# A change to a kernel

A Trainium2 kernel in raw Bass. Each change is traced through the code before it is run; then its result is given, and at the end why.

## The inputs

From the reference program:

~~~python
D_MODEL = 1024
BATCH = 1
SEQ = 512
DEPTH = 2
HEAD_DIM = 64
N_HEADS_A = D_MODEL // (2 * HEAD_DIM)
N_KV_GROUPS = 2
HEADS_PER_GROUP = N_HEADS_A // N_KV_GROUPS
A_WIDTH = N_HEADS_A * HEAD_DIM
KV_WIDTH = N_KV_GROUPS * HEAD_DIM
ROPE_DIM = HEAD_DIM // 4
ROPE_THETA = 500000.0
CMP_BLOCK = 32
CMP_STRIDE = 16
CMP_HIDDEN = 2 * HEAD_DIM
SEL_BLOCK = 64
SEL_TOPK = 16
WINDOW = 512
Q_CHUNK = 128
N_BRANCH = 3
CONV_WIDTH = 3
B_WIDTH = D_MODEL - A_WIDTH
P_IN = A_WIDTH + 6 * KV_WIDTH + N_BRANCH * N_HEADS_A + 3 * B_WIDTH
POOL_WINDOWS = (2, 4, 8, 16)
POOL_GROUP = D_MODEL // len(POOL_WINDOWS)
D_FF = 2816
N_EVEN = (DEPTH + 1) // 2
N_ODD = DEPTH // 2
EPS = 1e-6
NEG = -1e30
kernel_name = 'hybrid_nsa_shortconv_pool_macaron'
_drawn_inputs = setup_inputs
def setup_inputs(seed: int = 0) -> dict:
    key = jax.random.key(seed)
    ks = jax.random.split(key, 20)
    f32 = jnp.float32
    def nrm(k, shape, fan_in):
        return jax.random.normal(k, shape, f32) * (fan_in ** -0.5)
    def gain(k, shape):
        return 1.0 + 0.02 * jax.random.normal(k, shape, f32)
    x = jax.random.normal(ks[0], (BATCH, SEQ, D_MODEL), f32)
    positions = jnp.broadcast_to(jnp.arange(SEQ, dtype=jnp.int32), (BATCH, SEQ))
    return {
        'x': x,
        'positions': positions,
        'ffn_norm': gain(ks[1], (DEPTH, 2, D_MODEL)),
        'ffn_w_gate': nrm(ks[2], (DEPTH, 2, D_MODEL, D_FF), D_MODEL),
        'ffn_w_up': nrm(ks[3], (DEPTH, 2, D_MODEL, D_FF), D_MODEL),
        'ffn_w_down': nrm(ks[4], (DEPTH, 2, D_FF, D_MODEL), D_FF),
        'mix_norm': gain(ks[5], (DEPTH, D_MODEL)),
        'hyb_w_in': nrm(ks[6], (N_EVEN, D_MODEL, P_IN), D_MODEL),
        'hyb_q_norm': gain(ks[7], (N_EVEN, HEAD_DIM)),
        'hyb_k_norm': gain(ks[8], (N_EVEN, N_BRANCH, HEAD_DIM)),
        'hyb_cmp_pos': 0.02 * jax.random.normal(ks[9], (N_EVEN, 2, CMP_BLOCK, HEAD_DIM), f32),
        'hyb_cmp_w1': nrm(ks[10], (N_EVEN, 2, CMP_BLOCK * HEAD_DIM, CMP_HIDDEN), CMP_BLOCK * HEAD_DIM),
        'hyb_cmp_w2': nrm(ks[11], (N_EVEN, 2, CMP_HIDDEN, HEAD_DIM), CMP_HIDDEN),
        'hyb_conv_w': nrm(ks[12], (N_EVEN, CONV_WIDTH, B_WIDTH), CONV_WIDTH),
        'hyb_w_out': nrm(ks[13], (N_EVEN, A_WIDTH + B_WIDTH, D_MODEL), A_WIDTH + B_WIDTH),
        'pool_w': nrm(ks[14], (N_ODD, len(POOL_WINDOWS), POOL_GROUP, POOL_GROUP), POOL_GROUP),
        'pool_scale': 0.5 + 0.05 * jax.random.normal(ks[15], (N_ODD, D_MODEL), f32),
    }
def setup_inputs(seed=0):
    import zlib
    import numpy as np
    out = dict(_drawn_inputs(seed))
    spreads = {}
    factors = {'ffn_norm': 3.444,
     'hyb_q_norm': 8.0,
     'hyb_k_norm': 8.0,
     'hyb_cmp_pos': 8.0,
     'pool_scale': 8.0}
    for name, (base, spread) in spreads.items():
        noise = np.random.default_rng([zlib.crc32(name.encode()), seed]).standard_normal(out[name].shape)
        drawn = base * np.exp(spread * noise) if base else spread * noise
        out[name] = jnp.asarray(drawn.astype(out[name].dtype))
    for name, factor in factors.items():
        out[name] = (out[name] * factor).astype(out[name].dtype)
    return out
~~~

## The kernel

This version passes the check below. Parts that the changes do not touch are left out, as marked.

~~~python
from contextlib import ExitStack
import numpy as np
import concourse.bass as bass
from concourse import mybir
F32 = mybir.dt.float32
F32R = mybir.dt.float32r
BF16 = mybir.dt.bfloat16
I32 = mybir.dt.int32
ALU = mybir.AluOpType
ACT = mybir.ActivationFunctionType
AX_X = mybir.AxisListType.X
P = 128
T = 512
D = 1024
KD = D // P
F = 2816
KF = F // P
KH2 = KF // 2
DH = 64
HEADS = 8
NQ = 4
# ... lines 22 to 31 left out
FIRST, LAST = 2, KF // 2 - 1
STEPS = LAST - FIRST + 1
# ... lines 34 to 37 left out
WP = KD * P
UNITS = 8 + FORMS * STEPS + 2 * HALVES + KD
U_FFN = {0: 0}
U_MIX = U_FFN[0] + UNITS
U_LOOP = U_MIX + 6
U_OUT = U_LOOP + 16
U_FFN[1] = U_OUT + KD
U_FFN[2] = U_FFN[1] + UNITS
U_TAIL = U_FFN[2] + UNITS - 2
U_GROUP = (U_TAIL + 1, U_TAIL + 3, U_TAIL + 4, U_TAIL + 5)
U_FFN[3] = U_TAIL + 6
U_END = U_FFN[3] + UNITS
BLOCKS = [KD] * U_END
# ... lines 51 to 58 stand in the diff
    return u_form(ffn, FIRST + h, FORMS + i)
def u_last(ffn, d):
    return u_form(ffn, LAST, FORMS + d) + (ffn == 2 and d == KD - 1)
FORM_OF = {u_form(ffn, s, m): (ffn, s, m) for ffn in range(4) for s in range(FIRST, LAST + 1) for m in range(FORMS)}
HALF_OF = {u_half(ffn, h, i): (ffn, h, i) for ffn in range(4) for h in range(HALVES) for i in range(2)}
LAST_OF = {u_last(ffn, d): (ffn, d) for ffn in range(4) for d in range(KD)}
MADE_AS = {3: 1, 4: 2, 2: 3, 5: 4}
def step_landed_by(ffn, s):
    each = 64 * len(range(FIRST + (s - FIRST) % 2, LAST + 1, 2)) + 32
# ... lines 68 to 70 left out
def last_landed_by(ffn, d):
    return step_landed_by(ffn, LAST - 1 if d < 4 else LAST) + 32
# ... lines 73 to 80 stand in the diff
        BLOCKS[u_last(ffn, d)] = TAIL_TILES
for n in U_GROUP:
    BLOCKS[n] = 4
for u in range(4):
    DMAS[U_LOOP + 4 * u] = 2
for u in range(KD):
    DMAS[U_OUT + u] = 3
def landed_by(n):
    return 16 * sum(DMAS[m] for m in range(n + 1) if SLOT[m] == SLOT[n])
# ... lines 90 to 96 left out
STATS = ["x0", "x1", "ks", "kw", "q0", "q1", "q2", "kc", "q3", "x2", "x3", "x4", "x5"]
# ... lines 98 to 101 left out
R_FFN, R_MIX, R_PSC, R_CONV, R_QN, R_KN, R_POS, N_ROWS = 0, 32, 48, 56, 68, 69, 72, 104
# ... lines 103 to 133 left out
        for at, many in ((0, w), (N_BAND, counts)):
# ... lines 135 to 145 left out
def at_least(eng, sem, value):
    if isinstance(value, int) and value <= 0:
        return
    eng.wait_ge(sem, value)
def build(nc, A, out):
    with ExitStack() as ctx:
        def sb(name, shape, dt=F32, where=ctx):
            return where.enter_context(nc.sbuf_tensor(name, shape, dt))
        def sem(name):
            return ctx.enter_context(nc.semaphore(name))
# ... lines 156 to 163 left out
        out_rows = sb("out_rows", [P, NQ, D])
# ... lines 165 to 173 left out
        rstd = sb("rstd", [P, T])
# ... lines 175 to 194 left out
                turn_hi = sb("turn_hi", [P, KD * T], F32R, turn_ctx)
# ... lines 196 to 235 left out
        ps_stat = ctx.enter_context(nc.psum_tensor("ps_stat", [P, T], F32))
        ps_aux = ctx.enter_context(nc.psum_tensor("ps_aux", [P, T], F32))
        raw_landed = [sem(f"raw_landed{i}") for i in range(4)]
# ... lines 239 to 254 left out
        hi_ready = sem("hi_ready")
        lo_ready = sem("lo_ready")
        unit_done = sem("unit_done")
# ... lines 258 to 267 left out
        stat_done = sem("stat_done")
        ms_ready = sem("ms_ready")
        root_ready = sem("root_ready")
# ... lines 271 to 282 left out
        end_copied = [sem(f"end_copied{h}") for h in range(2)]
# ... lines 284 to 334 left out
        out_stored = sem("out_stored")
# ... lines 336 to 351 left out
        turn_lo_ready = sem("turn_lo_ready")
# ... lines 353 to 440 left out
        def _(sp):
# ... lines 442 to 445 left out
            def load(n, i, *parts):
                at_least(sp, lo_ready, n - 3 + 4 * i)
                for dst, src in parts:
                    sp.dma_start(dst, src).then_inc(raw_landed[SLOT[n]], 16)
# ... lines 450 to 458 left out
            def load_step(ffn, s):
                if s == FIRST:
# ... lines 461 to 466 left out
                    elif ffn == 2:
                        sp.wait_ge(lo_ready, U_FFN[2])
                    else:
                        sp.wait_ge(x_ready, KD * 6)
                elif s == FIRST + 1:
                    sp.wait_ge(lo_ready, U_FFN[ffn] + 8)
                else:
                    sp.wait_ge(lo_ready, u_form(ffn, s - 2, 6) + 1)
# ... lines 475 to 481 left out
            def load_half(ffn, h):
                if h:
                    sp.wait_ge(lo_ready, u_half(ffn, h - 1, 1) + 1)
# ... lines 485 to 491 left out
            def load_last(ffn, half):
                sp.wait_ge(lo_ready, u_form(ffn, LAST - 1 + half, 6) + 1)
                w = A["ffn_w_down"][ffn // 2, ffn % 2][:, half * 4 * P:(half + 1) * 4 * P]
                each = TAIL_TILES // 2
                for part_ in range(2):
                    f = 2 * HALVES + part_ * each
                    sp.dma_start(last_at(half)[:, part_ * each * 4 * P:(part_ + 1) * each * 4 * P].rearrange("p (k c) -> p k c", k=each),
                                 blocks_of(w[f * P:(f + each) * P, :])).then_inc(step_landed[(LAST - 1 + half - FIRST) % 2], 16)
# ... lines 500 to 535 left out
            def load_bands():
                sp.wait_ge(unit_done, U_OUT + KD)
# ... lines 538 to 542 left out
                             A["consts"][:, early + BAND_AT[3]:early + N_BAND]).then_inc(band_landed, 16)
            load_ffn(0)
# ... lines 545 to 550 stand in the diff
                sp.dma_start(w1_raw[:, u // 2, u % 2, :].rearrange("p (k f) -> p k f", f=P),
                             blocks_of(w1)).then_inc(w1_landed[u // 2], 16)
            with sp.Fori(0, 4) as i:
# ... lines 554 to 570 left out
            load_ffn(3)
            for first, end in OUT_PARTS:
# ... lines 573 to 582 stand in the diff
            mm = nc.tensor.matmul
            def three(bank, hi, lo, x_hi, x_lo, first, last, **kw):
# ... lines 585 to 587 left out
            def stat(index, weights, source, cols_=T):
                at_least(pe, ms_ready, index)
                mm(ps_stat[:, 0:cols_], weights, source, start=True, stop=True).then_inc(stat_done, 1)
            def total_stat(version):
                pe.wait_ge(ss_lo_ready, SUMS_OF[version])
                at_least(pe, ms_ready, STATS.index(f"x{version}"))
                mm(ps_stat[:, :], ones_r[:, :], ss_parts[:, 0, :], start=True, stop=False)
                mm(ps_stat[:, :], ones_r[:, :], ss_parts[:, 1, :], start=False, stop=True).then_inc(stat_done, 1)
            def high_first(bank, n, tiles, x_hi, x_lo, k0, first):
                pe.wait_ge(hi_ready, n + 1)
# ... lines 598 to 601 left out
                pe.wait_ge(lo_ready, n + 1)
                for k in tiles:
                    mm(bank, weight(w_lo, n, k * P, (k + 1) * P), tile_of(x_hi, k0 + k), start=False, stop=False)
            def first_unit():
                for place, k in enumerate(FIRST_ORDER):
# ... lines 607 to 612 left out
                    if place == 0:
                        pe.wait_ge(hi_ready, 1)
# ... lines 615 to 617 left out
                    if place == 0:
                        pe.wait_ge(lo_ready, 1)
# ... lines 620 to 626 stand in the diff
                    if version is not None:
# ... lines 628 to 631 left out
                last_mm.then_inc(unit_done, 1)
            def up(ffn, version, i, peeled):
                for u in range(4):
                    n, f = U_FFN[ffn] + 4 * i + u, 2 * i + u // 2
                    at_least(pe, up_scaled if u % 2 else gate_scaled, 4 * ffn + f - 1)
# ... lines 637 to 654 left out
            def first_pair(n):
                pe.wait_ge(lo_ready, n + 2)
# ... lines 657 to 664 left out
                for m in range(2):
# ... lines 666 to 669 left out
                    last_mm.then_inc(unit_done, 1)
            def spread_rstd():
# ... lines 672 to 675 left out
                last_mm.then_inc(stat_done, 1)
# ... lines 677 to 680 left out
            def leave(d):
                pe.wait_ge(x_ready, KD * 6 + d + 1)
                at_least(pe, out_copied, d - 3)
                for q in range(NQ):
                    t = nc.tensor.transpose(ps_s[:, d % 4, q * P:(q + 1) * P], x_t[:, d * T + q * P:d * T + (q + 1) * P],
                                            ident)
                t.then_inc(out_turned, 1)
# ... lines 688 to 702 left out
            def mix_group(g):
                pe.wait_ge(lo_ready, U_GROUP[g] + 1)
# ... lines 705 to 708 left out
                last_mm.then_inc(unit_done, 1)
            def form(ffn, s, m):
# ... lines 711 to 730 left out
                pe.wait_ge(lo_ready, n + 1)
# ... lines 732 to 743 left out
                last_mm.then_inc(unit_done, 1)
            def half_round(ffn, h):
# ... lines 746 to 748 left out
                else:
                    pe.wait_ge(turn_lo_ready, q_of(ffn, 2 * r + 1) + 1)
                for i in range(2):
# ... lines 752 to 754 left out
                    pe.wait_ge(lo_ready, n + 1)
# ... lines 756 to 760 left out
                    last_mm.then_inc(unit_done, 1)
            def last_round(ffn, version_out):
                c = ffn
                def blocks(d, tiles):
                    n = u_last(ffn, d)
# ... lines 766 to 770 left out
                pe.wait_ge(turn_lo_ready, q_of(ffn, LAST))
                for d in range(2):
                    pe.wait_ge(part_added, 4 * HALVES * (c + 1) - 2)
                    pe.wait_ge(lo_ready, u_last(ffn, d) + 1)
                    blocks(d, range(TAIL_TILES - 2))
                pe.wait_ge(turn_lo_ready, q_of(ffn, LAST) + 1)
                for d in range(2):
                    blocks(d, range(TAIL_TILES - 2, TAIL_TILES)).then_inc(unit_done, 1)
                for d in range(2, KD):
                    pe.wait_ge(x_ready, KD * version_out + d - 1)
                    pe.wait_ge(lo_ready, u_last(ffn, d) + 1)
# ... lines 782 to 789 stand in the diff
                    if ffn == 3:
                        leave(d - 2)
                    if ffn == 2 and d >= KD - 2:
                        mix_group(d - KD + 2)
            def run_ffn(ffn, version, version_out):
                up(ffn, version, 0, True)
                up(ffn, version, 1, False)
                for s in range(FIRST, LAST + 1):
                    for m in range(FORMS):
                        form(ffn, s, m)
                    if s < LAST:
# ... lines 801 to 820 left out
            def project(n, i, p, **kw):
                at_least(pe, proj_scaled, p - 3 + 4 * i)
# ... lines 823 to 825 left out
            def head_stat(name, tile, i=0):
                pe.wait_ge(head_sq, head_tiles(name) + i)
                pe.wait_ge(ms_ready, STATS.index(name) + i)
                mm(ps_stat[:, :], block_ones, tile, start=True, stop=True).then_inc(stat_done, 1)
# ... lines 830 to 864 left out
            project(U_MIX, 0, 0, version=1)
            project(U_MIX + 1, 0, 1, midway=(2, lambda: total_stat(1)))
            project(U_MIX + 2, 0, 2)
            head_stat("ks", sq[:, :])
            project(U_MIX + 3, 0, 3)
            head_stat("kw", sq[:, :])
            project(U_MIX + 4, 0, 4)
            project(U_MIX + 5, 0, 5)
# ... lines 873 to 877 left out
            def project_four(b, i, extra=None, fresh=False):
                for u in range(4):
# ... lines 880 to 885 left out
                        extra[1]()
# ... lines 887 to 893 stand in the diff
            for c in range(2):
# ... lines 895 to 897 left out
            def kc_stat():
                pe.wait_ge(head_sq, head_tiles("kc"))
                pe.wait_ge(ms_ready, STATS.index("kc"))
                mm(ps_stat[:, 0:2 * NCP], block_ones, kcm[:, 0, :], start=True, stop=True).then_inc(stat_done, 1)
# ... lines 902 to 908 left out
            def scores(j, s):
# ... lines 910 to 914 left out
                at_least(pe, exp_done, 8 * j + s - 1)
# ... lines 916 to 923 left out
            def scores_c(j):
                at_least(pe, c_pt_ready, j)
                mm(ps_stat[:, 0:2 * NQ * NCP].rearrange("p (c g n) -> p c g n", c=NQ, g=2), ident_b[:, :],
                   mask_b[:, P:P + NQ * NCP].rearrange("p (c n) -> p c n", c=NQ).unsqueeze(2).to_broadcast([P, NQ, 2, NCP]),
                   start=True, stop=False)
                for c in range(NQ):
                    last_mm = mm(ps_stat[:, c * 2 * NCP:(c + 1) * 2 * NCP], qf[:, j * T + c * P:j * T + (c + 1) * P],
# ... lines 931 to 1000 left out
            def from_conv(d):
# ... lines 1002 to 1006 left out
                pe.wait_ge(lo_ready, n + 1)
# ... lines 1008 to 1010 left out
            def from_attention(d):
# ... lines 1012 to 1016 left out
                last_mm.then_inc(unit_done, 1)
# ... lines 1018 to 1028 left out
            def token_sums():
# ... lines 1030 to 1032 left out
                last_mm.then_inc(stat_done, 1)
# ... lines 1034 to 1048 left out
            pe.wait_ge(lo_ready, U_GROUP[2] + 1)
# ... lines 1050 to 1056 left out
            pe.wait_ge(lo_ready, U_GROUP[3] + 1)
# ... lines 1058 to 1063 left out
            mix(2, NQ - 1, 1).then_inc(unit_done, 1)
            mix(3, NQ - 1, 0)
            pe.wait_ge(xg_lo_ready, KD * XG_OF[4] + 8)
            for b in range(NQ):
                mix(3, b, 1).then_inc(z_done if b < NQ - 1 else unit_done, 1)
# ... lines 1069 to 1072 left out
        @block.scalar
        def _(act):
# ... lines 1075 to 1081 stand in the diff
                        act.wait_ge(s_made, 4 * q_of(ffn, s) + MADE_AS[m])
                    else:
                        act.wait_ge(step_landed[(s - FIRST) % 2], step_landed_by(ffn, s))
                elif n in HALF_OF:
                    act.wait_ge(half_landed, half_landed_by(*HALF_OF[n][:2]))
                elif n in LAST_OF:
                    ffn, d = LAST_OF[n]
                    act.wait_ge(step_landed[(LAST - 1 + d // 4 - FIRST) % 2], last_landed_by(ffn, d))
# ... lines 1090 to 1096 stand in the diff
                nc.scalar.activation(tile_of(xg_hi, d), tile_of(x_t, d), ACT.Copy,
                                     scale=cols[:, bass.ds(gain + d, 1)]).then_inc(xg_hi_ready, 1)
            def take_x(version, d, gain, odd=None):
                at_least(act, ss_step, KD * version + d - 1)
# ... lines 1101 to 1105 left out
            def sums_high(version):
                act.wait_ge(ss_step, KD * (version + 1))
                copy(ss_parts[:, 0, :], ss[:, :]).then_inc(ss_hi_ready, 1)
            def root(name, width, cols_=T, i=0):
                index = STATS.index(name) + i
                act.wait_ge(stat_done, index + 1)
                at_least(act, root_ready, index)
                query = name[0] == "q"
                nc.scalar.activation(ms[:, 0:cols_], ps_stat[:, 0:cols_], ACT.Sqrt, scale=1.0 if query else 1.0 / width,
                                     bias=eps_q_col if query else eps_col[:, :]).then_inc(ms_ready, 1)
            def scale_x(ffn, c, gain):
                x = x_t[:, :].rearrange("p (h k c) -> p h k c", h=2, k=4)
                for h in range(2):
                    for k in range(2):
                        at = gain + 4 * h + 2 * c + k
                        last = nc.scalar.activation(scaled_x(c)[:, h, k, :], x[:, h, 2 * c + k, :], ACT.Copy,
                                                    scale=cols[:, at:at + 1])
                last.then_inc(x_scaled, 1)
# ... lines 1124 to 1126 left out
            def first_pairs(ffn):
                n, f = U_FFN[ffn], 4 * ffn
                def silu(u):
                    act.wait_ge(gate_scaled, f + u + 1)
                    nc.scalar.activation(work[:, u % 2, :], work[:, u % 2, :], ACT.Silu).then_inc(silu_ready, 1)
# ... lines 1132 to 1142 stand in the diff
                high(1)
                split(n + 7)
                silu(2)
# ... lines 1146 to 1148 left out
                silu(3)
# ... lines 1150 to 1154 left out
            def pair_high(ffn, s):
                at = turn_at(2 * s)
                act.wait_ge(pair_product, q_of(ffn, s) + 1)
                copy(turn_hi[:, at:at + 2 * T], work[:, :, :].rearrange("p a t -> p (a t)")).then_inc(turn_hi_ready, 1)
            def snapshot(ffn, s, m, dst):
                act.wait_ge(unit_done, u_form(ffn, s, m) + 1)
                copy(dst, ps_s[:, s % 2 + 2 * (m == 3), :].rearrange("p (m c) -> p m c", m=2)).then_inc(snapped, 1)
            def step(ffn, s):
# ... lines 1163 to 1178 left out
                if s < LAST:
                    split(n + 9)
                    pair_of_silu(q)
                    pair_high(ffn, s)
                    split(n + 10)
                if ffn == 0 and s == LAST - 2:
                    rope_tables()
# ... lines 1186 to 1196 stand in the diff
                act.wait_ge(x_landed[NQ * h + q], 16)
# ... lines 1198 to 1200 left out
            def first_high(d):
# ... lines 1202 to 1205 left out
                nc.scalar.activation(tile_of(xg_hi, d), turned_banks[d] if d else tile_of(x_t, 0), ACT.Copy,
                                     scale=cols[:, R_FFN + d:R_FFN + d + 1]).then_inc(xg_hi_ready, 1)
            def first_root():
                for q in range(1, NQ):
                    square_tokens(1, q)
                act.wait_ge(ss_step, KD)
# ... lines 1212 to 1233 stand in the diff
                last_round(ffn, version_out, gain)
# ... lines 1235 to 1246 left out
            act.dma_start(rows[R_FFN:R_MIX, :], A["ffn_norm"].rearrange("l h (k p) -> (l h k) p", p=P)).then_inc(gains_landed, 16)
# ... lines 1248 to 1261 left out
            def square(name, dst, src, i=0):
                act.wait_ge(stat_done, STATS.index(name) + i)
# ... lines 1264 to 1341 left out
                        convolved_high(i, work2[:, :])
# ... lines 1343 to 1349 stand in the diff
                c = s % 4
# ... lines 1351 to 1360 left out
            def take_c(j):
                act.wait_ge(c_pt_done, j + 1)
                copy(ptc[0:2 * NCP, :], ps_stat[0:2 * NCP, :]).then_inc(c_pt_ready, 1)
# ... lines 1364 to 1399 left out
            for d in range(KD):
                split(U_OUT + d + 2)
                take_x(2, d, R_FFN + 8)
            run_ffn(1, 2, 3, R_FFN + 16)
# ... lines 1404 to 1407 left out
            def pooled(d):
# ... lines 1409 to 1417 stand in the diff
            act.wait_ge(ss_step, KD * 4 + KD - 2)
# ... lines 1419 to 1421 left out
            act.wait_ge(stat_done, STATS.index("x4") + 1)
            nc.scalar.activation(root_t, ps_aux[:, 0:NQ], ACT.Sqrt, scale=1.0 / D, bias=eps_col[:, :]).then_inc(ms_ready, 1)
            act.wait_ge(root_ready, STATS.index("x4") + 1)
            for b in (0, 2):
                scale_tokens(0, b)
            split(U_FFN[3])
# ... lines 1428 to 1430 left out
            split(U_FFN[3] + 1)
            for d in range(KD):
                pooled(d)
# ... lines 1434 to 1439 stand in the diff
            stt = nc.vector.scalar_tensor_tensor
            ts = nc.vector.tensor_scalar
            steps = [0]
            def then(ins):
                steps[0] += 1
# ... lines 1445 to 1451 stand in the diff
            def sums_low(version):
                dve.wait_ge(ss_hi_ready, SUMS_OF[version])
                tt(ss_parts[:, 1, :], ss[:, :], f32(ss_parts[:, 0, :]), ALU.subtract).then_inc(ss_lo_ready, 1)
            def invert(name, dst, cols_=T, i=0):
                if name[0] != "x":
                    at_least(dve, gained, head_tiles(name) - 1 + i)
                dve.wait_ge(ms_ready, STATS.index(name) + i + 1)
                nc.vector.reciprocal(dst, ms[:, 0:cols_]).then_inc(root_ready, 1)
# ... lines 1460 to 1463 left out
            def leave(d):
                dve.wait_ge(out_turned, d + 1)
                nc.vector.tensor_copy(out_rows[:, :, d * P:(d + 1) * P],
                                      ps_s[:, d % 4, :].rearrange("p (q f) -> p q f", q=NQ)).then_inc(out_copied, 1)
            def x_forms(ffn, c):
                i = 2 * ffn + c
                dve.wait_ge(x_scaled, i + 1)
                if c:
                    dve.wait_ge(t_made, i)
                x, t = scaled_x(c), differences(c)
                b11, b12, b21, b22 = x[:, 0, :, H:T], x[:, 0, :, 0:H], x[:, 1, :, H:T], x[:, 1, :, 0:H]
                tt(t[:, 0, :, :], b12, b11, ALU.subtract).then_inc(t_step, 1)
                tt(t[:, 2, :, :], b22, b12, ALU.subtract)
                dve.wait_ge(t_step, 2 * i + 1)
                tt(t[:, 1, :, :], b22, t[:, 0, :, :], ALU.subtract).then_inc(t_step, 1)
                dve.wait_ge(t_step, 2 * i + 2)
                tt(t[:, 3, :, :], b21, t[:, 1, :, :], ALU.subtract).then_inc(t_made, 1)
# ... lines 1481 to 1484 left out
            def sum_1(ffn, s):
                dve.wait_ge(step_landed[(s - FIRST) % 2], step_landed_by(ffn, s))
                dve.wait_ge(lo_ready, u_form(ffn, s - 1, 3) + 1 if s > FIRST else U_FFN[ffn] + 8)
# ... lines 1488 to 1492 left out
            def sum_2(ffn, s):
                dve.wait_ge(lo_ready, u_form(ffn, s, 0) + 1)
# ... lines 1495 to 1497 left out
            def sum_4(ffn, s):
                dve.wait_ge(lo_ready, u_form(ffn, s, 1) + 1)
# ... lines 1500 to 1502 left out
            def first_pairs(ffn, version):
                n, f = U_FFN[ffn], 4 * ffn
                def gate_of(u):
                    dve.wait_ge(unit_done, n + 2 * u + 1)
                    dve.wait_ge(root_ready, STATS.index(f"x{version}") + 1)
                    tt(work[:, u % 2, :], ps_s[:, u % 2, :], rstd[:, :], ALU.mult).then_inc(gate_scaled, 1)
                def up_of(u):
                    dve.wait_ge(unit_done, n + 2 * u + 2)
                    tt(work2[:, :], ps_s[:, 2 + u % 2, :], rstd[:, :], ALU.mult).then_inc(up_scaled, 1)
# ... lines 1512 to 1515 left out
                    tt(a, a, work2[:, :], ALU.mult).then_inc(a_ready, 1)
# ... lines 1517 to 1526 stand in the diff
                    angles()
                x_forms_low(ffn, 0)
                low_of(0)
                gate_of(1)
                up_of(1)
# ... lines 1532 to 1536 left out
                gate_of(2)
                sum_1(ffn, FIRST)
                sum_3(ffn, FIRST)
                up_of(2)
# ... lines 1541 to 1544 left out
                gate_of(3)
                split(n + 9)
                sum_4(ffn, FIRST)
                up_of(3)
# ... lines 1549 to 1553 left out
            def rstd_of(first, *shape):
                ap = rstd[:, first:first + H]
# ... lines 1556 to 1558 left out
            def add_to(ffn, s, m, dst):
                dve.wait_ge(unit_done, u_form(ffn, s, m) + 1)
                dve.wait_ge(snapped, 3 * q_of(ffn, s) + {1: 1, 4: 3, 5: 2}[m])
                tt(dst, in_halves(ps_s[:, s % 2 + 2 * (m != 4), :]), dst, ALU.add).then_inc(added, 1)
            def scale_last(ffn, s):
                dve.wait_ge(unit_done, u_form(ffn, s, 6) + 1)
# ... lines 1565 to 1570 left out
            def pair_low(ffn, s):
                at = turn_at(2 * s)
                dve.wait_ge(turn_hi_ready, q_of(ffn, s) + 1)
                tt(turn_lo[:, at:at + 2 * T], work[:, :, :].rearrange("p a t -> p (a t)"), f32(turn_hi[:, at:at + 2 * T]),
                   ALU.subtract).then_inc(turn_lo_ready, 1)
            def add_half(ffn, h, i):
                before = 4 * HALVES * ffn + KD * (h // 2 - 1) + h % 2 * 4 + 2 * i
                dve.wait_ge(unit_done, u_half(ffn, h, i) + 1)
# ... lines 1579 to 1583 left out
            def step(ffn, s):
# ... lines 1585 to 1595 left out
                if s < LAST:
                    sum_1(ffn, s + 1)
                split(n + 6)
                if s < LAST:
# ... lines 1600 to 1608 left out
                if s < LAST:
# ... lines 1610 to 1612 left out
                    pair_low(ffn, s)
                    add_half(ffn, s - FIRST, 0)
                    split(n + 10)
# ... lines 1616 to 1634 stand in the diff
                dve.wait_ge(part_added, 4 * HALVES * (ffn + 1) - KD + d + 1)
# ... lines 1636 to 1640 left out
            def end_low():
                dve.wait_ge(end_turned, 2)
                nc.vector.tensor_copy(out_rows[:, 2:4, D - P:D],
                                      ps_s[:, 0, 0:2 * P].rearrange("p (q f) -> p q f", q=2)).then_inc(end_copied[1], 1)
# ... lines 1645 to 1647 left out
            def first_low(d):
                dve.wait_ge(xg_hi_ready, FIRST_ORDER.index(d) + 1)
                stt(tile_of(xg_lo, d), turned_banks[d] if d else tile_of(x_t, 0), cols[:, R_FFN + d:R_FFN + d + 1], f32(tile_of(xg_hi, d)),
                    ALU.mult, ALU.subtract).then_inc(xg_lo_ready, 1)
            def first_rstd():
                for d in COPY_ORDER[2:]:
                    copy_x(d)
                dve.wait_ge(token_sq, 2 * NQ)
                tt(root_t, sums_t[:, 0:NQ], sums_t[:, NQ:2 * NQ], ALU.add).then_inc(ss_step, KD)
                dve.wait_ge(ms_ready, 1)
                nc.vector.reciprocal(rstd_t, root_t).then_inc(token_rstd, 1)
                dve.wait_ge(token_rstd, 1)
                for q in range(NQ):
                    last = ts(work2[:, q * P:(q + 1) * P], ident, rstd_t[:, q:q + 1], None, ALU.mult)
                last.then_inc(diag_ready, 1)
# ... lines 1663 to 1672 left out
            def sum_squares():
                dve.wait_ge(sq_ready, KD * 5)
                then(tt(sq_tiles[:, 0:4, :], sq_tiles[:, 0:4, :], sq_tiles[:, 4:8, :], ALU.add))
                split(U_FFN[3] + 2)
# ... lines 1677 to 1705 stand in the diff
                last_round(ffn, version_out, gain)
# ... lines 1707 to 1722 left out
            def scaled(n, p, dst, src_rows=slice(0, P), i=0):
                dve.wait_ge(unit_done, n + 1 + 4 * i)
                bank = ps_y[:, 0, :] if p == LAST_P else ps_s[:, p % 4, :]
                tt(dst, bank[src_rows, :], rstd[src_rows, :], ALU.mult).then_inc(proj_scaled, 1)
            def gain_and_norm(name, gain, dst, cols_=T, i=0):
                dve.wait_ge(root_ready, STATS.index(name) + 1 + i)
# ... lines 1729 to 1737 left out
            def pairs_of(n, p, c):
                dve.wait_ge(unit_done, n + 1)
                e = prob[:, c, :].rearrange("p (g t) -> p g t", g=2)
                for g in range(2):
                    rows_ = slice(g * DH, (g + 1) * DH)
                    tt(e[0:DH, g, 0:T], ps_s[rows_, p % 4, :], rstd[rows_, :],
# ... lines 1744 to 1760 left out
            dve.wait_ge(root_ready, STATS.index("x1") + 1)
# ... lines 1762 to 1778 left out
            tt(vt[:, :], ps_s[:, 2, :], rstd[:, :], ALU.mult).then_inc(proj_scaled, 1)
# ... lines 1780 to 1791 left out
            def project_four(b, i, extra=None):
# ... lines 1793 to 1797 left out
                for u in range(4):
# ... lines 1799 to 1802 left out
                    if u == 1:
                        invert(name, ss[:, :], i=i)
# ... lines 1805 to 1839 left out
                tt(at, at, vt[:, :], ALU.mult).then_inc(ob_ready, 1)
# ... lines 1841 to 1847 stand in the diff
                tt(kcv[:, :, :].rearrange("p a b -> p (a b)"), ps_aux[:, 0:4 * NCP], ones[:, :],
                   ALU.mult).then_inc(aux_free, 1)
            def kc_norm():
                invert("kc", ss[:, 0:2 * NCP], 2 * NCP)
# ... lines 1852 to 1939 left out
            for d in range(KD):
                split(U_OUT + d + 2)
                dve.wait_ge(unit_done, U_OUT + d + 1)
                tt(tile_of(x_t, d), ps_s[:, 2 + d % 2, :], tile_of(x_t, d), ALU.add).then_inc(x_ready, 1)
                xg_low(2, d, R_FFN + 8)
            run_ffn(1, 2, 3, R_FFN + 16)
# ... lines 1946 to 1949 left out
            def add_pooled(d):
# ... lines 1951 to 1960 stand in the diff
            dve.wait_ge(ss_step, KD * 5)
# ... lines 1962 to 1965 left out
            nc.vector.reciprocal(rstd_t, root_t).then_inc(root_ready, 1)
            dve.wait_ge(root_ready, STATS.index("x4") + 1)
# ... lines 1968 to 1971 left out
            dve.wait_ge(unit_done, U_FFN[3])
            scale_tokens(1, 3)
            split(U_FFN[3])
            add_pooled(0)
            add_pooled(1)
            xg_low(5, 0, R_FFN + 24)
            add_pooled(2)
            xg_low(5, 1, R_FFN + 24)
            split(U_FFN[3] + 1)
            for d in range(3, KD):
                add_pooled(d)
                xg_low(5, d - 1, R_FFN + 24)
            xg_low(5, KD - 1, R_FFN + 24)
# ... lines 1985 to 1987 left out
        def _(pool):
# ... lines 1989 to 1995 left out
            def sums(version, tiles=KD):
                for d in range(tiles):
                    pool.wait_ge(sq_ready, KD * (version - 1) + d + 1)
                    if d == 0:
                        at_least(pool, stat_done, STATS.index(f"x{version}"))
# ... lines 2001 to 2004 left out
            def cosine(name, slot_, i=0):
                pool.wait_ge(gained, head_tiles(name) + i)
                at_least(pool, rope_ready, head_tiles(name) - 1 + i)
                tt(m1[:, :], work[:, slot_, :], cos_t[:, 0:T], ALU.mult).then_inc(m1_ready, 1)
# ... lines 2009 to 2016 stand in the diff
                    then(ts(step_, turns, part * many, None, ALU.mult))
# ... lines 2018 to 2044 left out
            with pool.Fori(0, 3) as i:
# ... lines 2046 to 2063 left out
            def split_low(n):
                pool.wait_ge(hi_ready, n + 1)
                tt(weight(w_lo, n, 0, KD * P), raw[:, SLOT[n], 0:KD * P], f32(weight(w_hi, n, 0, KD * P)),
                   ALU.subtract).then_inc(lo_ready, 1)
# ... lines 2068 to 2091 left out
~~~

## The check

Each version is built for the chip and then run in the instruction-level simulator with its race detector on. The run must end, and the outputs must be finite and agree with the reference within bounds. A version can fail by a data race, a semaphore race, a deadlock, NaN or inf, wrong values, a read of memory that it has not written, or a refusal by the build. The simulator fills memory that was never written with NaN and refuses most reads of bytes that still belong to an earlier tile.

## Change 1, to the kernel above

~~~diff
--- before.py
+++ after.py
@@ -51,8 +51,7 @@
 DMAS = [1] * U_END
 STARTS = (0, U_MIX, U_FFN[2], U_FFN[3])
 SLOT = [(n - max(at for at in STARTS if at <= n)) % 4 for n in range(U_END)]
-W_AT = [(n - U_MIX) % 2 * KH2 * P for n in range(U_END)]
-W_FREE = [n - 1 for n in range(U_END)]
+W_AT = [n % 3 * WP for n in range(U_END)]
 def u_form(ffn, s, m):
     return U_FFN[ffn] + 8 + (FORMS + 2) * (s - FIRST) + m
 def u_half(ffn, h, i):
@@ -73,8 +72,6 @@
 for ffn in range(4):
     for j in range(UNITS + (4 if ffn == 2 else 0)):
         n = U_FFN[ffn] + j
-        W_AT[n] = j % 3 * WP
-        W_FREE[n] = n - (2 if j > 1 else 1)
         if j >= 8:
             DMAS[n] = 0
     for d in range(KD):
@@ -545,6 +542,7 @@
             w_in = A["hyb_w_in"][0]
             for u, col in enumerate((COL_KS, COL_KW, COL_KC, COL_VC, COL_VS, COL_VW)):
                 load(U_MIX + u, 0, (slot(U_MIX + u), blocks_of(w_in[:, col:col + P])))
+            sp.wait_ge(unit_done, U_MIX)
             sp.dma_start(gate_raw[:, :, :], blocks_of(w_in[:, COL_G:COL_G + 24])).then_inc(gate_w_landed, 16)
             for u in range(4):
                 w1 = A["hyb_cmp_w1"][0, u // 2][(u % 2) * KD * P:(u % 2 + 1) * KD * P, :]
@@ -573,10 +571,9 @@
                 sp.wait_ge(out_copied, end)
                 sp.dma_start(out[0, :, first * P:end * P].rearrange("(q p) f -> p q f", p=P),
                              out_rows[:, :, first * P:end * P]).then_inc(out_stored, 16)
-            for h in range(2):
-                sp.wait_ge(end_copied[h], 1)
-                sp.dma_start(out[0, h * 2 * P:(h + 1) * 2 * P, D - P:D].rearrange("(q p) f -> p q f", p=P),
-                             out_rows[:, 2 * h:2 * h + 2, D - P:D]).then_inc(out_stored, 16)
+            sp.wait_ge(end_copied[1], 1)
+            sp.dma_start(out[0, 2 * P:4 * P, D - P:D].rearrange("(q p) f -> p q f", p=P),
+                         out_rows[:, 2:4, D - P:D]).then_inc(out_stored, 16)
             sp.wait_ge(out_stored, 16 * (len(OUT_PARTS) + 2))
         @block.tensor
         def _(pe):
@@ -620,7 +617,8 @@
                     last_mm = mm(ps_s[:, 0, :], lo, tile_of(xg_hi, k), start=False, stop=place == KD - 1)
                 last_mm.then_inc(unit_done, 1)
             def unit(n, i, bank, x_hi, x_lo, k0=0, first=True, last=True, version=None, midway=None):
-                pe.wait_ge(lo_ready, n + 1 + 4 * i)
+                n += 4 * i
+                pe.wait_ge(lo_ready, n + 1)
                 for k in range(BLOCKS[n]):
                     if midway and k == midway[0]:
                         midway[1]()
@@ -782,8 +780,8 @@
                     if ffn == 3 and d == KD - 1:
                         blocks(d, range(TAIL_TILES // 2))
                         leave(KD - 3)
+                        leave(KD - 2)
                         blocks(d, range(TAIL_TILES // 2, TAIL_TILES)).then_inc(unit_done, 1)
-                        leave(KD - 2)
                         leave_last()
                         return
                     blocks(d, range(TAIL_TILES)).then_inc(unit_done, 1)
@@ -887,7 +885,7 @@
                     if u == 2 and extra:
                         extra[2]()
             project_four(0, 0, fresh=True)
-            with pe.Fori(1, 3) as i:
+            for i in (1, 2):
                 project_four(0, i)
             aux_start("w2")
             pe.wait_ge(w2_landed, 32)
@@ -1075,7 +1073,8 @@
             def copy(dst, src):
                 return nc.scalar.copy(dst, src)
             def split(n, i=0):
-                at_least(act, unit_done, W_FREE[n] + 4 * i)
+                n += 4 * i
+                at_least(act, unit_done, n - 2)
                 if n in FORM_OF:
                     ffn, s, m = FORM_OF[n]
                     if m in MADE_AS:
@@ -1090,7 +1089,7 @@
                 elif n in U_GROUP:
                     act.wait_ge(mix_landed, 16 * 4)
                 else:
-                    act.wait_ge(raw_landed[SLOT[n]], landed_by(n) + 16 * DMAS[n] * i)
+                    act.wait_ge(raw_landed[SLOT[n]], landed_by(n))
                 source, shaped = split_shapes(n)
                 copy(shaped(weight(w_hi, n, 0, BLOCKS[n] * P)), source).then_inc(hi_ready, 1)
             def xg_high(d, gain):
@@ -1132,11 +1131,13 @@
                 def high(u):
                     act.wait_ge(a_ready, f + u + 1)
                     copy(tile_of(turn_hi, u), work[:, u % 2, :]).then_inc(act_hi_ready, 1)
-                split(n + 4)
+                if ffn == 3:
+                    silu(0)
                 x_forms_high(ffn, 0)
                 x_forms_high(ffn, 1)
-                split(n + 5)
-                silu(0)
+                if ffn < 3:
+                    split(n + 5)
+                    silu(0)
                 high(0)
                 split(n + 6)
                 silu(1)
@@ -1186,11 +1187,11 @@
                     nc.scalar.preload_act_table(ACT.Silu)
             def last_round(ffn, version_out, gain):
                 pair_of_silu(q_of(ffn, LAST))
+                split(u_last(ffn, 2))
+                pair_high(ffn, LAST)
                 for d in range(KD if ffn != 2 else KD - 2):
-                    if u_last(ffn, d) + 2 < U_END:
-                        split(u_last(ffn, d) + 2)
-                    if d == 0:
-                        pair_high(ffn, LAST)
+                    if d < KD - 1 and u_last(ffn, d) + 3 < U_END:
+                        split(u_last(ffn, d) + 3)
                     if ffn < 3:
                         take_x(version_out, d, gain, d % 2)
             def square_tokens(h, q):
@@ -1212,22 +1213,27 @@
                 nc.scalar.activation(root_t, root_t, ACT.Sqrt, scale=1.0 / D, bias=eps_col[:, :]).then_inc(ms_ready, 1)
             def run_ffn(ffn, version, version_out, gain):
                 n = U_FFN[ffn]
-                if version and version < 5:
-                    sums_high(version)
-                split(n + 2)
                 if version == 0:
+                    split(n + 2)
                     first_root()
                     nc.scalar.preload_act_table(ACT.Silu)
                     split(n + 3)
-                for c in range(2):
-                    scale_x(ffn, c, R_FFN + KD * ffn)
-                    if version and c == (version == 5):
-                        split(n + 3)
-                if version == 5:
-                    sums_high(version)
-                if version:
+                    scale_x(ffn, 0, R_FFN)
+                    scale_x(ffn, 1, R_FFN)
+                    split(n + 4)
+                else:
+                    if version < 5:
+                        sums_high(version)
+                    split(n + 2)
+                    scale_x(ffn, 0, R_FFN + KD * ffn)
+                    split(n + 3)
+                    if version == 5:
+                        sums_high(version)
+                        split(n + 4)
+                    scale_x(ffn, 1, R_FFN + KD * ffn)
                     root(f"x{version}", D)
                     nc.scalar.preload_act_table(ACT.Silu)
+                    split(n + (5 if version == 5 else 4))
                 first_pairs(ffn)
                 for s in range(FIRST, LAST + 1):
                     step(ffn, s)
@@ -1343,7 +1349,7 @@
             def convolved_high(j, at):
                 act.wait_ge(ob_ready, j + 1)
                 copy(tile_of(ob_hi, j), at).then_inc(ob_hi_ready, 1)
-            with act.Fori(0, 3) as i:
+            for i in range(3):
                 project_four(0, i)
             def exps(j, s):
                 j, s = j + s // 8, s % 8
@@ -1409,9 +1415,8 @@
                 act.wait_ge(x_ready, KD * 5 + d + 1)
                 xg_high(d, R_FFN + 24)
                 nc.scalar.activation(sq_tiles[:, d, :], tile_of(x_t, d), ACT.Square).then_inc(sq_ready, 1)
-            split(U_TAIL + 2)
+            split(U_GROUP[1])
             take_x(4, KD - 2, R_MIX + KD)
-            split(U_GROUP[1])
             nc.scalar.preload_act_table(ACT.Sqrt)
             split(U_GROUP[2])
             split(U_GROUP[3])
@@ -1434,6 +1439,9 @@
             run_ffn(3, 5, 6, None)
             act.wait_ge(end_turned, 1)
             copy(out_rows[:, 0:2, D - P:D], ps_s[:, 3, 0:2 * P].rearrange("p (q f) -> p q f", q=2)).then_inc(end_copied[0], 1)
+            act.wait_ge(end_copied[0], 1)
+            act.dma_start(out[0, 0:2 * P, D - P:D].rearrange("(q p) f -> p q f", p=P),
+                          out_rows[:, 0:2, D - P:D]).then_inc(out_stored, 16)
         @block.vector
         def _(dve):
             tt = nc.vector.tensor_tensor
@@ -1445,7 +1453,8 @@
                 ins.then_inc(dve_step, 1)
                 dve.wait_ge(dve_step, steps[0])
             def split(n, i=0):
-                dve.wait_ge(hi_ready, n + 1 + 4 * i)
+                n += 4 * i
+                dve.wait_ge(hi_ready, n + 1)
                 source, shaped = split_shapes(n)
                 tt(shaped(weight(w_lo, n, 0, BLOCKS[n] * P)), source, shaped(f32(weight(w_hi, n, 0, BLOCKS[n] * P))),
                    ALU.subtract).then_inc(lo_ready, 1)
@@ -1517,10 +1526,40 @@
                 def low_of(u):
                     dve.wait_ge(act_hi_ready, f + u + 1)
                     tt(tile_of(turn_lo, u), work[:, u % 2, :], f32(tile_of(turn_hi, u)), ALU.subtract).then_inc(act_lo_ready, 1)
-                split(n + 4)
-                gate_of(0)
-                up_of(0)
-                split(n + 5)
+                if version == 0:
+                    split(n + 2)
+                    first_rstd()
+                    split(n + 3)
+                    x_forms(ffn, 0)
+                    dve.wait_ge(stat_done, 1)
+                    nc.vector.tensor_copy(rstd[:, :], ps_stat[:, :]).then_inc(root_ready, 1)
+                    gate_of(0)
+                    up_of(0)
+                    split(n + 4)
+                    x_forms(ffn, 1)
+                    split(n + 5)
+                elif version == 5:
+                    sum_squares()
+                    split(n + 3)
+                    sums_low(version)
+                    split(n + 4)
+                    invert("x5", rstd[:, :])
+                    gate_of(0)
+                    up_of(0)
+                    x_forms(ffn, 0)
+                    split(n + 5)
+                    x_forms(ffn, 1)
+                else:
+                    sums_low(version)
+                    split(n + 2)
+                    x_forms(ffn, 0)
+                    split(n + 3)
+                    x_forms(ffn, 1)
+                    invert(f"x{version}", rstd[:, :])
+                    split(n + 4)
+                    gate_of(0)
+                    up_of(0)
+                    split(n + 5)
                 product_of(0)
                 if ffn == 0:
                     positions()
@@ -1616,19 +1655,19 @@
                     sum_4(ffn, s + 1)
             def last_round(ffn, version_out, gain):
                 product(q_of(ffn, LAST))
+                split(u_last(ffn, 2))
+                pair_low(ffn, LAST)
                 for d in range(KD if ffn != 2 else KD - 2):
                     n = u_last(ffn, d)
-                    if n + 2 < U_END:
-                        split(n + 2)
-                    if d == 0:
-                        pair_low(ffn, LAST)
+                    if ffn == 3 and d == KD - 1:
+                        leave(KD - 3)
+                        leave(KD - 2)
                     add_last(ffn, d)
+                    if d < KD - 1 and n + 3 < U_END:
+                        split(n + 3)
                     if ffn < 3:
                         xg_low(version_out, d, gain)
-                    elif d == KD - 1:
-                        leave(KD - 3)
-                        leave(KD - 2)
-                    elif d > 1:
+                    elif 1 < d < KD - 1:
                         leave(d - 2)
             def add_last(ffn, d):
                 dve.wait_ge(unit_done, u_last(ffn, d) + 1)
@@ -1677,29 +1716,6 @@
                 then(tt(sq_tiles[:, 0:2, :], sq_tiles[:, 0:2, :], sq_tiles[:, 2:4, :], ALU.add))
                 tt(ss[:, :], sq_tiles[:, 0, :], sq_tiles[:, 1, :], ALU.add).then_inc(ss_step, KD)
             def run_ffn(ffn, version, version_out, gain):
-                n = U_FFN[ffn]
-                if version == 0:
-                    split(n + 2)
-                    first_rstd()
-                    split(n + 3)
-                    dve.wait_ge(stat_done, 1)
-                    nc.vector.tensor_copy(rstd[:, :], ps_stat[:, :]).then_inc(root_ready, 1)
-                    x_forms(ffn, 0)
-                    x_forms(ffn, 1)
-                elif version == 5:
-                    sum_squares()
-                    x_forms(ffn, 0)
-                    x_forms(ffn, 1)
-                    split(n + 3)
-                    sums_low(version)
-                else:
-                    sums_low(version)
-                    split(n + 2)
-                    x_forms(ffn, 0)
-                    split(n + 3)
-                    x_forms(ffn, 1)
-                if version:
-                    invert(f"x{version}", rstd[:, :])
                 first_pairs(ffn, version)
                 for s in range(FIRST, LAST + 1):
                     step(ffn, s)
@@ -1841,7 +1857,7 @@
             def convolved_low(j, at):
                 dve.wait_ge(ob_hi_ready, j + 1)
                 tt(tile_of(ob_lo, j), at, f32(tile_of(ob_hi, j)), ALU.subtract).then_inc(ob_lo_ready, 1)
-            with dve.Fori(0, 3) as i:
+            for i in range(3):
                 project_four(0, i)
             def compressed():
                 dve.wait_ge(aux_done, AUX.index("w2") + 1)
@@ -1951,10 +1967,9 @@
                 dve.wait_ge(band_done, d + 1)
                 stt(tile_of(x_t, d), band_banks[d], cols[:, R_PSC + d:R_PSC + d + 1], tile_of(x_t, d), ALU.mult,
                     ALU.add).then_inc(x_ready, 1)
-            split(U_TAIL + 2)
             add_last(2, KD - 2)
+            split(U_GROUP[1])
             xg_low(4, KD - 2, R_MIX + KD)
-            split(U_GROUP[1])
             split(U_GROUP[2])
             add_last(2, KD - 1)
             split(U_GROUP[3])
@@ -2009,8 +2024,8 @@
             nc.gpsimd.memset(sin_t[:, T:TE], 0.0)
             then(nc.gpsimd.memset(cos_t[:, T:TE], 0.0))
             pool.wait_ge(angle_ready, 1)
-            pool.wait_ge(lo_ready, U_FFN[0] + 8)
-            for many in (1024.0, 1.0):
+            for many, steps_done in ((1024.0, 2), (1.0, 4)):
+                pool.wait_ge(turn_lo_ready, steps_done)
                 then(ts(turns, ang, 1.0 / (2 * np.pi * many), ROUND, ALU.mult, ALU.add))
                 then(ts(turns, turns, ROUND, None, ALU.subtract))
                 for part in PI_PARTS:
~~~

### Trace

1. Hunks in order.
- `W_AT` becomes `n % 3 * WP` for every unit, and `W_FREE` goes. This touches w_hi/w_lo placement.
- SP gains `wait_ge(unit_done, U_MIX)` before gate_raw.
- The store of out rows 0:256 in the last 128 columns moves from SP to ACT.
- PE `unit` shifts n by 4*i.
- PE `leave(KD - 2)` moves inside block d=7.
- The project_four loops on PE, ACT and DVE are unrolled.
- ACT and DVE `split` shift n, and ACT waits for `n - 2`.
- First-pair and run_ffn orders change on ACT and DVE.
- last_round splits one unit further ahead.
- The ffn 2 tail splits are reordered.
- Pool's rope part waits on turn_lo_ready 2 and 4.

2. Numbers. The printed HALVES value is missing. The forms run m=0..6 and the steps s=2..10, so FORMS=7 and STEPS=9. Taking one half per step below LAST, `s < LAST`, HALVES=8 and UNITS=8+63+16+8=95. Then U_MIX=95, U_LOOP=101, U_OUT=117, U_FFN[1]=125, U_FFN[2]=220, U_TAIL=313, U_GROUP=(314,316,317,318), U_FFN[3]=319, U_END=414.

3. Is a weight slot free when it is rewritten? Unit n sits in slot n%3, and the previous holder is n-3. Its completion makes unit_done n-2, which is exactly ACT's wait. DVE's low part follows `hi_ready, n + 1`. First trips: n=2 needs nothing, n=3 needs 1. Middle: 316 (slot 1) follows 313 and needs 314. Last: 413 needs 411. Mix(2) increments before the end of mix(3), so the count 318 names unit 317. A slot is 1024 columns and the FFN units already used three of them, so w_hi and w_lo reach 3072. This holds.

4. Does every reader use the shifted name? A shift of 4 changes n%3, so an unshifted reader would be wrong. PE does `n += 4 * i` before both the wait and `BLOCKS[n]`; ACT and DVE do so before `weight`. `landed_by(n)` with the shifted n adds 16*DMAS each trip. SLOT repeats every 4, and DMAS is 2 at U_LOOP+4u, so the value equals the old one. SP's Fori loads by raw slot, which does not involve W_AT. Pool's `split_low(n)` takes no i; its call sites are not printed.

5. Unrolling: PE runs i=1,2, and ACT and DVE run i=0,1,2. Waits such as `p - 3 + 4 * i` become integers, and `at_least` drops only those at or below zero. Pool keeps Fori(0, 3) with the same counts, so its pairing is unchanged.

6. Which waits were implied by the old `n - 1`? In the mix part, split(96) used to wait for unit_done 95, so SP's load(100), waiting for lo_ready 97, implied that FFN 0 was finished. Now split(96) waits only for 94. gate_raw and w1_raw follow in SP order and would lose this, but `sp.wait_ge(unit_done, U_MIX)` restores it. Could that wait hang? Units 0..94 need neither gate_raw nor w1_raw, so no. In the output part, take_x is still behind x_ready, which DVE gives after `unit_done, U_OUT + d + 1`. PE's bank reuse was never ordered by lo_ready, since DVE splits U_OUT+d+2 before adding d. Its own guard is in omitted lines.

7. FFN 0 start. ACT: splits 2, 3, both scale_x, split 4, x_forms_high twice, split 5, silu(0). DVE: splits 2, 3, x_forms 0, stat wait, rstd, gate_of(0), up_of(0), split 4, x_forms 1, split 5, product. Does up_of(0) overwrite the diagonal in work2 too early? `dve.wait_ge(stat_done, 1)` precedes it. Split 4 needs two units, and x_forms 1 needs only scale_x. ACT's x_forms_high(1) waits for DVE work that depends on ACT's split 4, already issued. There is no cycle.

8. FFN 3 start. ACT: split 321, scale 0, split 322, sums_high, split 323, scale 1, root, split 324, silu(0). DVE: sum_squares (with split 321), split 322, sums_low, split 323, invert, gate, up, x_forms 0, split 324, x_forms 1, product. Split 323 needs units 319 and 320; total_stat there, if it lies in them, has its sums from both engines already. root follows total_stat, and invert follows root. gate_of(0) gives gate_scaled for silu(0). high(0) still comes after x_forms_high(1), so turn_hi is written after both x_forms. Where scaled_x and differences lie is not printed. FFN 1 and 2 keep their order, except that ACT's split n+4 now sits before first_pairs.

9. last_round. ACT: split(last 2) needs the final form done, then pair_high. At d=0, split(last 3) waits for unit last 0, which needs pair_low; that comes before DVE's add_last(0). DVE does add_last(d) and then split(d+3), matching ACT's order. At d=6 both split next+1, and d=7 splits nothing, so the end index equals the old one. For ffn 3, d=5 gives 411+3=414, refused by `< U_END`. Its raw load needs only lo_ready from units up to last 5.

10. Ffn 2 tail: d=3,4,5 give 313, 314, 315, then 316, 317, 318 on both engines, with none missing or doubled. Split 314 also waits for mix_landed, one step sooner; its load's wait is not printed. Split 317 needs unit 314, which is issued before unit 315. Split 318 on ACT needs 315, whose x_ready requirement is add_last(5). DVE does add_last(7) before split 318. This closes.

11. Ending. PE: half of block 7, leave(5), leave(6), rest. leave(6) needs x_ready 55, given by add_last(6) at d=6, and out_copied 3. DVE copies 5 and 6 before waiting for unit 7, and PE turns them before finishing it, so the orders agree. Does leave(6), in ps_s bank 2, hit block 7's open sum? The old leave(6) followed unit 7 with nothing ordering it after add_last(7)'s read, so a shared bank would already have collided. The Trainium skill's PSUM page limits first_mm clearing to the bank it writes, so another bank's open sum survives.

12. ACT store: `act.wait_ge(end_copied[0], 1)` orders it after the copy, and a DMA issued from ACT is legal. SP waits for the sum of all out_stored increments, which no subset can reach.

13. Pool's rope part: turn_lo_ready reaches 2 and 4 after steps 3 and 5. rope_tables is called at s=8, so the printed steps those waits need come first. ang was written before. No cycle shows.

14. Nothing printed fails. The riskiest access is the three-slot weight rewrite across the mix part, closed by `at_least(act, unit_done, n - 2)` with the shifted n; the lost implied wait is closed by the new SP wait. The omitted aliases leave some risk. The forecast is a pass.

Verdict before the run: it passes the check (chance of passing: 77 in 100).

### Result

The version passed the check. It also gave the right result on a Trainium2 chip.

## Why change 1 passed

A near version failed with a data race:

~~~text
RaceCondition: Single-core race (core 0)
WRITE(w1_raw) without proper synchronization with prior op READ(turn_hi) which is PE instruction #2255, but this WRITE is only synchronized with PE instructions through #2252. The current op is SDMA packets on HWDGE queue of SP (qSPDynamicHW) engines 0,1,2,3,4,5,6,7,8,9,10,11,12,13,14,15 (#91 on engine 0).
Prior Instruction I-3042 :  PE Matmult out=[dt.float32@ps_y_set+512:[[1024, 128], [1, 512]]] in=[dt.float32r@turn_hi_set:[[4096, 128], [1, 512]], dt.float32r@w_lo_set+1024:[[3072, 128], [1, 128]]] start_tensor_calc=False stop_tensor_calc=False tile_size=(128, 128) tile_position=(0, 0) 
[cut]
~~~

From that version to this one:

~~~diff
--- before.py
+++ after.py
@@ -543,4 +543,5 @@
             for u, col in enumerate((COL_KS, COL_KW, COL_KC, COL_VC, COL_VS, COL_VW)):
                 load(U_MIX + u, 0, (slot(U_MIX + u), blocks_of(w_in[:, col:col + P])))
+            sp.wait_ge(unit_done, U_MIX)
             sp.dma_start(gate_raw[:, :, :], blocks_of(w_in[:, COL_G:COL_G + 24])).then_inc(gate_w_landed, 16)
             for u in range(4):
~~~

The change frees a weight slot one unit sooner. ACT's split waited for `W_FREE[n] = n - 1` through the mix units and now waits for `n - 2`. SP's loads had relied on the older wait. `load(U_MIX + 5, ...)`, unit 100, waits for lo_ready 97, so unit 96 is split. That split used to need unit_done 95, which is all of FFN 0. It now needs 94, which covers units 0 to 93 only. Unit 94, `u_last(0, 7)`, may still be running when SP goes on to gate_raw and w1_raw.

The near version lacked only `sp.wait_ge(unit_done, U_MIX)`. Its message names the SP write to w1_raw against PE's read of turn_hi. PE #2255 is read, and the write is ordered only through #2252. The weight operand `w_lo_set+1024` is slot 1, and 94 % 3 = 1, so the matmul is very likely unit 94's. The message also shows that the two buffers share memory; their declarations are not both printed.

The added wait needs count 95. `last_round` issues unit 94 with `.then_inc(unit_done, 1)` on its last matmul, and PE's matmuls complete in order by the TensorE page. Units 0 to 94 need none of the loads behind the wait, so it cannot hang. The rule is the message's: a write must be ordered after earlier reads of the same bytes.

The trace in hindsight. The forecast was right, and for the real cause. Step 6 decided it: it found the implied wait lost between 95 and 94 and the new SP wait that restores it. The near version's message confirms this.

Step 7 is false in "x_forms 1 needs only scale_x": with c = 1 it also has `dve.wait_ge(t_made, i)`, here value 1, and the t_step waits. DVE's own earlier work meets them, so the no-cycle finding stands.

Step 2's HALVES = 8 was inferred; `u_last` gives 94 for FFN 0's last unit, which agrees. Step 8's aliases, step 10's mix load, step 11's bank for block 7 and step 13's ang rested on left-out lines or inference; the simulator pass shows no race there, and the chip run gave the right result.

To carry over. When a slot-reuse wait is loosened, follow each DMA that was ordered only through that wait, by way of another semaphore, and recount the last unit it still covers against every buffer the DMA may overlay.
